# Expert-mixing accumulators: one PSUM pair for all prompt tiles with an early copy-out, and the freed pair used for dot-product outputs

A Trainium2 kernel in raw Bass, reviewed for correctness before it was run.

## The reference

~~~python
import functools
import jax, jax.numpy as jnp
from jax import lax
import numpy as np
D_MODEL = 1024
BATCH = 1
SEQ = 512
DEPTH = 1
DEC_BATCH = 8
DEC_SEQ = 1
PAST_LEN = 2048
PAGE_SIZE = 128
HEAD_DIM = 64
HEADS_A = 8
DILATED_CONFIGS = ((128, 1), (512, 4), (2048, 16))
WINDOW_A = 2048
HEADS_B = 8
KV_HEADS_B = 2
GROUP_B = HEADS_B // KV_HEADS_B
WINDOW_B = 128
BLOCK = 128
ROPE_THETA = 10000.0
NORM_EPS = 1e-6
NEG_INF = -1e30
SCALE = HEAD_DIM ** -0.5
WIDTH_A = HEADS_A * HEAD_DIM
WIDTH_B = HEADS_B * HEAD_DIM
KV_WIDTH_B = KV_HEADS_B * HEAD_DIM
IN_WIDTHS = (WIDTH_A, WIDTH_A, WIDTH_A, WIDTH_B, KV_WIDTH_B, KV_WIDTH_B, D_MODEL, D_MODEL)
D_IN = sum(IN_WIDTHS)
SPLIT_POINTS = tuple(int(v) for v in np.cumsum(IN_WIDTHS)[:-1])
N_KEYS = 128
N_EXPERTS = N_KEYS * N_KEYS
PEER_HEADS = 8
PEER_TOPK = 16
PEER_HALF = 128
PEER_QUERY_DIM = 2 * PEER_HALF
PEER_CHUNK = 128
kernel_name = 'hybrid_dilated_swa_peer_step'
def rms_norm(x, g):
    xf = x.astype(jnp.float32)
    y = xf * lax.rsqrt(jnp.mean(xf * xf, axis=-1, keepdims=True) + NORM_EPS)
    return (y * g.astype(jnp.float32)).astype(x.dtype)
def rotary(x, pos):
    inv = ROPE_THETA ** (-jnp.arange(0, HEAD_DIM, 2, dtype=jnp.float32) / HEAD_DIM)
    ang = pos.astype(jnp.float32)[:, None] * inv[None, :]
    cos, sin = jnp.cos(ang)[:, None, :], jnp.sin(ang)[:, None, :]
    x1, x2 = jnp.split(x.astype(jnp.float32), 2, axis=-1)
    return jnp.concatenate([x1 * cos - x2 * sin, x2 * cos + x1 * sin], axis=-1).astype(x.dtype)
def masked_softmax(s, mask, sink):
    s = jnp.where(mask, s, NEG_INF)
    m = s.max(axis=-1)
    if sink is not None:
        m = jnp.maximum(m, sink)
    e = jnp.exp(s - m[..., None])
    denom = e.sum(axis=-1)
    if sink is not None:
        denom = denom + jnp.exp(sink - m)
    return e / denom[..., None], m + jnp.log(denom)
def band_attention(q, k, v, window, sink):
    n, L, kvh, g, dh = q.shape
    nb = -(-L // BLOCK)
    pad = nb * BLOCK - L
    qb = jnp.pad(q, ((0, 0), (0, pad), (0, 0), (0, 0), (0, 0))).reshape(n, nb, BLOCK, kvh, g, dh)
    kp = jnp.pad(k, ((0, 0), (BLOCK, pad), (0, 0), (0, 0))).reshape(n, nb + 1, BLOCK, kvh, dh)
    vp = jnp.pad(v, ((0, 0), (BLOCK, pad), (0, 0), (0, 0))).reshape(n, nb + 1, BLOCK, kvh, dh)
    kw = jnp.concatenate([kp[:, :-1], kp[:, 1:]], axis=2)
    vw = jnp.concatenate([vp[:, :-1], vp[:, 1:]], axis=2)
    s = jnp.einsum('nbqkgd,nbckd->nbkgqc', qb, kw, preferred_element_type=jnp.float32) * SCALE
    a = jnp.arange(BLOCK)[:, None]
    c = jnp.arange(2 * BLOCK)[None, :]
    off = BLOCK + a - c
    kpos = jnp.arange(nb)[:, None, None] * BLOCK + c[None] - BLOCK
    mask = ((off >= 0) & (off <= window))[None] & (kpos >= 0)
    p, lse = masked_softmax(s, mask[None, :, None, None], sink)
    o = jnp.einsum('nbkgqc,nbckd->nbqkgd', p.astype(vw.dtype), vw, preferred_element_type=jnp.float32)
    o = o.reshape(n, nb * BLOCK, kvh, g, dh)[:, :L].astype(q.dtype)
    lse = lse.transpose(0, 1, 4, 2, 3).reshape(n, nb * BLOCK, kvh, g)[:, :L]
    return o, lse
def gathered_attention(q, kc, vc, idx, sink):
    valid = idx >= 0
    safe = jnp.maximum(idx, 0)
    kg = jnp.take(kc, safe, axis=1)
    vg = jnp.take(vc, safe, axis=1)
    s = jnp.einsum('nskgd,nsjkd->nskgj', q, kg, preferred_element_type=jnp.float32) * SCALE
    p, lse = masked_softmax(s, valid[None, :, None, None, :], sink)
    o = jnp.einsum('nskgj,nsjkd->nskgd', p.astype(vg.dtype), vg, preferred_element_type=jnp.float32)
    return o.astype(q.dtype), lse
def to_strided(x, d):
    n, L = x.shape[:2]
    rest = x.shape[2:]
    return x.reshape(n, L // d, d, *rest).swapaxes(1, 2).reshape(n * d, L // d, *rest)
def from_strided(x, d):
    nd, Ld = x.shape[:2]
    rest = x.shape[2:]
    n = nd // d
    return x.reshape(n, d, Ld, *rest).swapaxes(1, 2).reshape(n, Ld * d, *rest)
def combine_by_denominator(outs, lses):
    w = jax.nn.softmax(jnp.stack(lses).astype(jnp.float32), axis=0)
    o = jnp.einsum('cnshg,cnshgd->nshgd', w, jnp.stack(outs).astype(jnp.float32))
    return o.astype(outs[0].dtype)
def prompt_mixers(qa, ka, va, qb, kb, vb, sink):
    s = qa.shape[1]
    outs, lses = [], []
    for window, dil in DILATED_CONFIGS:
        o, lse = band_attention(to_strided(qa, dil), to_strided(ka, dil), to_strided(va, dil),
                                window // dil, None)
        outs.append(from_strided(o, dil))
        lses.append(from_strided(lse, dil))
    oa = combine_by_denominator(outs, lses)
    ob, _ = band_attention(qb, kb, vb, WINDOW_B, sink[:, :, None])
    keep_a = min(WINDOW_A, s)
    keep_b = min(WINDOW_B, s)
    state = (ka[:, s - keep_a:], va[:, s - keep_a:], kb[:, s - keep_b:], vb[:, s - keep_b:])
    return oa, ob, state
def sample_mixers(qa, ka, va, qb, kb, vb, sink, ck_a, cv_a, ck_b, cv_b):
    s = qa.shape[1]
    kca = jnp.concatenate([ck_a, ka], axis=1)
    vca = jnp.concatenate([cv_a, va], axis=1)
    qi_a = ck_a.shape[1] + jnp.arange(s)
    outs, lses = [], []
    for window, dil in DILATED_CONFIGS:
        idx = qi_a[:, None] - dil * jnp.arange(window // dil + 1)[None, :]
        o, lse = gathered_attention(qa, kca, vca, idx, None)
        outs.append(o)
        lses.append(lse)
    oa = combine_by_denominator(outs, lses)
    kcb = jnp.concatenate([ck_b, kb], axis=1)
    vcb = jnp.concatenate([cv_b, vb], axis=1)
    qi_b = ck_b.shape[1] + jnp.arange(s)
    idx_b = qi_b[:, None] - jnp.arange(WINDOW_B + 1)[None, :]
    ob, _ = gathered_attention(qb, kcb, vcb, idx_b, sink)
    ma, mb = kca.shape[1], kcb.shape[1]
    keep_a = min(WINDOW_A, ma)
    keep_b = min(WINDOW_B, mb)
    state = (kca[:, ma - keep_a:], vca[:, ma - keep_a:], kcb[:, mb - keep_b:], vcb[:, mb - keep_b:])
    return oa, ob, state
def peer(xn, w_q, sub_keys, u_tab, v_tab):
    t = xn.shape[0]
    q = (xn @ w_q).reshape(t, PEER_HEADS, 2, PEER_HALF)
    s = jnp.einsum('thpc,pnc->thpn', q, sub_keys, preferred_element_type=jnp.float32)
    top_s, top_i = lax.top_k(s, PEER_TOPK)
    cand_s = (top_s[:, :, 0, :, None] + top_s[:, :, 1, None, :]).reshape(t, PEER_HEADS, PEER_TOPK ** 2)
    cand_e = (top_i[:, :, 0, :, None] * N_KEYS + top_i[:, :, 1, None, :]).reshape(t, PEER_HEADS, PEER_TOPK ** 2)
    best_s, best_j = lax.top_k(cand_s, PEER_TOPK)
    experts = jnp.take_along_axis(cand_e, best_j, axis=-1).reshape(t, PEER_HEADS * PEER_TOPK)
    gates = jax.nn.softmax(best_s, axis=-1).reshape(t, PEER_HEADS * PEER_TOPK)
    pad = (-t) % PEER_CHUNK
    nc = (t + pad) // PEER_CHUNK
    xp = jnp.pad(xn, ((0, pad), (0, 0))).reshape(nc, PEER_CHUNK, D_MODEL)
    ep = jnp.pad(experts, ((0, pad), (0, 0))).reshape(nc, PEER_CHUNK, PEER_HEADS * PEER_TOPK)
    gp = jnp.pad(gates, ((0, pad), (0, 0))).reshape(nc, PEER_CHUNK, PEER_HEADS * PEER_TOPK)
    def expert_block(args):
        xb, eb, gb = args
        u = jnp.take(u_tab, eb, axis=0)
        act = jax.nn.gelu(jnp.einsum('cd,ced->ce', xb, u, preferred_element_type=jnp.float32),
                          approximate=False)
        v = jnp.take(v_tab, eb, axis=0)
        out = jnp.einsum('ce,ced->cd', (gb * act).astype(v.dtype), v, preferred_element_type=jnp.float32)
        return out.astype(xb.dtype)
    out = lax.map(expert_block, (xp, ep, gp))
    return out.reshape(nc * PEER_CHUNK, D_MODEL)[:t]
def trunk_layer(x, pos, mix_fn, g_mix, w_in, w_a, w_b, w_o, g_ffn, w_pq, sub_keys, u_tab, v_tab):
    n, s, _ = x.shape
    xn = rms_norm(x, g_mix)
    z = xn @ w_in
    qa, ka, va, qb, kb, vb, ga, gb = jnp.split(z, SPLIT_POINTS, axis=-1)
    qa = rotary(qa.reshape(n, s, HEADS_A, HEAD_DIM), pos).reshape(n, s, HEADS_A, 1, HEAD_DIM)
    ka = rotary(ka.reshape(n, s, HEADS_A, HEAD_DIM), pos)
    va = va.reshape(n, s, HEADS_A, HEAD_DIM)
    qb = rotary(qb.reshape(n, s, HEADS_B, HEAD_DIM), pos).reshape(n, s, KV_HEADS_B, GROUP_B, HEAD_DIM)
    kb = rotary(kb.reshape(n, s, KV_HEADS_B, HEAD_DIM), pos)
    vb = vb.reshape(n, s, KV_HEADS_B, HEAD_DIM)
    oa, ob, state = mix_fn(qa, ka, va, qb, kb, vb)
    ya = oa.reshape(n, s, WIDTH_A) @ w_a
    yb = ob.reshape(n, s, WIDTH_B) @ w_b
    merged = jax.nn.sigmoid(ga) * ya + jax.nn.sigmoid(gb) * yb
    h = x + merged @ w_o
    hn = rms_norm(h, g_ffn)
    y = h + peer(hn.reshape(n * s, D_MODEL), w_pq, sub_keys, u_tab, v_tab).reshape(n, s, D_MODEL)
    return y, state
def setup_inputs(seed: int = 0) -> dict:
    key = jax.random.key(seed)
    ks = jax.random.split(key, 20)
    def nrm(k, shape, scale):
        return jax.random.normal(k, shape, jnp.float32) * scale
    win_a = min(WINDOW_A, PAST_LEN)
    win_b = min(WINDOW_B, PAST_LEN)
    return {
        'x_prompt': nrm(ks[0], (BATCH, SEQ, D_MODEL), 1.0),
        'x_sample': nrm(ks[1], (DEC_BATCH, DEC_SEQ, D_MODEL), 1.0),
        'cache_a_k': nrm(ks[2], (DEPTH, DEC_BATCH, win_a, HEADS_A, HEAD_DIM), 1.0),
        'cache_a_v': nrm(ks[3], (DEPTH, DEC_BATCH, win_a, HEADS_A, HEAD_DIM), 1.0),
        'cache_b_k': nrm(ks[4], (DEPTH, DEC_BATCH, win_b, KV_HEADS_B, HEAD_DIM), 1.0),
        'cache_b_v': nrm(ks[5], (DEPTH, DEC_BATCH, win_b, KV_HEADS_B, HEAD_DIM), 1.0),
        'norm_mix': 1.0 + nrm(ks[6], (DEPTH, D_MODEL), 0.1),
        'w_in': nrm(ks[7], (DEPTH, D_MODEL, D_IN), D_MODEL ** -0.5),
        'w_branch_a': nrm(ks[8], (DEPTH, WIDTH_A, D_MODEL), WIDTH_A ** -0.5),
        'w_branch_b': nrm(ks[9], (DEPTH, WIDTH_B, D_MODEL), WIDTH_B ** -0.5),
        'w_out': nrm(ks[10], (DEPTH, D_MODEL, D_MODEL), D_MODEL ** -0.5),
        'sink_b': nrm(ks[11], (DEPTH, HEADS_B), 0.5),
        'norm_ffn': 1.0 + nrm(ks[12], (DEPTH, D_MODEL), 0.1),
        'w_peer_q': nrm(ks[13], (DEPTH, D_MODEL, PEER_HEADS * PEER_QUERY_DIM), D_MODEL ** -0.5),
        'peer_sub_keys': nrm(ks[14], (DEPTH, 2, N_KEYS, PEER_HALF), PEER_HALF ** -0.5),
        'peer_u': nrm(ks[15], (DEPTH, N_EXPERTS, D_MODEL), D_MODEL ** -0.5),
        'peer_v': nrm(ks[16], (DEPTH, N_EXPERTS, D_MODEL), 0.5),
        'norm_final': 1.0 + nrm(ks[17], (D_MODEL,), 0.1),
    }
def reference(x_prompt, x_sample, cache_a_k, cache_a_v, cache_b_k, cache_b_v, norm_mix, w_in,
              w_branch_a, w_branch_b, w_out, sink_b, norm_ffn, w_peer_q, peer_sub_keys, peer_u,
              peer_v, norm_final):
    pos_p = jnp.arange(x_prompt.shape[1])
    pos_s = PAST_LEN + jnp.arange(x_sample.shape[1])
    hp, hs = x_prompt, x_sample
    new_p = ([], [], [], [])
    new_s = ([], [], [], [])
    for l in range(DEPTH):
        weights = (norm_mix[l], w_in[l], w_branch_a[l], w_branch_b[l], w_out[l], norm_ffn[l],
                   w_peer_q[l], peer_sub_keys[l], peer_u[l], peer_v[l])
        sink = sink_b[l].astype(jnp.float32).reshape(KV_HEADS_B, GROUP_B)
        hp, st_p = trunk_layer(hp, pos_p, functools.partial(prompt_mixers, sink=sink), *weights)
        hs, st_s = trunk_layer(hs, pos_s,
                               functools.partial(sample_mixers, sink=sink, ck_a=cache_a_k[l],
                                                 cv_a=cache_a_v[l], ck_b=cache_b_k[l],
                                                 cv_b=cache_b_v[l]),
                               *weights)
        for lst, arr in zip(new_p, st_p):
            lst.append(arr)
        for lst, arr in zip(new_s, st_s):
            lst.append(arr)
    y_prompt = rms_norm(hp, norm_final)
    y_sample = rms_norm(hs, norm_final)
    a_k_p, a_v_p, b_k_p, b_v_p = [jnp.stack(lst) for lst in new_p]
    a_k_s, a_v_s, b_k_s, b_v_s = [jnp.stack(lst) for lst in new_s]
    return (y_prompt, y_sample, a_k_p, a_v_p, b_k_p, b_v_p, a_k_s, a_v_s, b_k_s, b_v_s)
_drawn_inputs = setup_inputs
def setup_inputs(seed=0):
    import zlib
    import numpy as np
    out = dict(_drawn_inputs(seed))
    spreads = {}
    factors = {'sink_b': 7.301}
    for name, (base, spread) in spreads.items():
        noise = np.random.default_rng([zlib.crc32(name.encode()), seed]).standard_normal(out[name].shape)
        drawn = base * np.exp(spread * noise) if base else spread * noise
        out[name] = __import__('jax').numpy.asarray(drawn.astype(out[name].dtype))
    for name, factor in factors.items():
        out[name] = (out[name] * factor).astype(out[name].dtype)
    return out
~~~

## The kernel before

This version passed the check below.

Parts that the change does not touch are left out, as marked.

~~~python
import numpy as np
import concourse.bass as bass
from concourse import mybir
from contextlib import ExitStack
P = 128
D = 1024
KO = D // P
SEQ, DEC, PAST = 512, 8, 2048
TILES = SEQ // P
SAMPLE = TILES
ALL = TILES + 1
HD, HA, HB, KVB = 64, 8, 8, 2
NH = HA + HB
WA, WB, WK = HA * HD, HB * HD, KVB * HD
QA, KA, VA, QB, KB, VB = 0, WA, 2 * WA, 3 * WA, 3 * WA + WB, 3 * WA + WB + WK
ZW = 3 * WA + WB + 2 * WK
D_IN = ZW + 2 * D
SCALE = HD ** -0.5
NEG = -1e30
EPS = 1e-6
CHUNK = 512
NK, PH, TOPK = 128, 8, 16
SLOTS = PH * TOPK
RECTS = [(0, 1, 16), (1, 1, 8), (2, 2, 5), (4, 4, 3), (8, 8, 1)]
assert all(any(a0 <= a < a0 + na and b < nb for a0, na, nb in RECTS)
           for a in range(TOPK) for b in range(TOPK) if (a + 1) * (b + 1) <= TOPK)
RECTS_AT = [(a, na, nb, sum(m * n for _, m, n in RECTS[:i])) for i, (a, na, nb) in enumerate(RECTS)]
CAND = sum(m * n for _, m, n in RECTS)
LOW = -3e38
FAR = 96
QUAD = 4
GATES = 4 * ALL
SLOT0, LAG = 29, 5
G = 2
R = P // G
NHEADS = TILES * PH
UQ = (TILES * SLOTS + DEC) // QUAD
TILE_Q = SLOTS // QUAD
SQ = 124
S0 = SQ * QUAD
RANK = {0: 0, 1: 1, 2: 2, SAMPLE: 3, 3: 4}
def prompt_slot(s):
    return s if s < S0 else s - DEC if s >= S0 + DEC else None
def asked(p):
    return p if p < S0 else p + DEC
def asked_q(p):
    return asked(p * QUAD) // QUAD
HELD_FROM = {t: max(t * TILE_Q, 38) for t in range(1, TILES)}
LAGS_FIRST = {"query": 0, "query_out": 0, "score": 1, "score_out": 1, "lists": 2, "sums": 3, "pick": 4, "spread": 5, "weigh": 5,
              "index": 6}
LAGS = {"query": 0, "query_out": 0, "score": 1, "score_out": 1, "lists": 3, "sums": 4, "pick": 5, "spread": 6, "weigh": 7, "index": 8}
def head_at(t, h):
    if t == 0:
        return (24, 27, 31, 34, 38, 41, 44, 46)[h]
    return SLOT0 + {1: 20, 2: 51, 3: 75, SAMPLE: 99}[t] + {1: 4, SAMPLE: 2}.get(t, 3) * h
def slot_of(i):
    return i if i < 18 else 17 + (i - 17) // 2 if i < 23 else i - 3
def layout():
    plan = [[] for _ in range(SLOT0 + UQ + LAG + 7)]
    def put(x, *piece):
        plan[x].append(piece)
    for q in range(UQ + LAG + 1):
        put(SLOT0 + q, "quad", q)
    for i in range(TILES * NH):
        x = i if i < NH else (25, 26, 26, 27, 27, 28, 28, 28)[i - NH] if i < NH + 8 else SLOT0 + slot_of(i - NH - 8)
        t, hd = divmod(i, NH)
        if hd == 0 and t == 0:
            put(x, "gate", 0)
# ... lines 69 to 74 left out
        elif hd == 0:
            put(x if t > 1 else 21, "turned", t)
            put(x if t > 1 else NH, "post", t - 1)
            put(x if t > 1 else 24, "first", t)
        if hd == HA + 1:
# ... lines 80 to 130 left out
PLAN = layout()
BIG = ("gate", "branches", "out", "query")
USES = {"gate": 1, "gate_sum": 1, "turned": 4, "post": 2, "sample_soft": 2, "sample_turn": 1, "sample_back": 1, "branches": 2, "merged": 2, "out": 1,
# ... lines 134 to 148 left out
FIRST = {"quad": 0, "gelu": 1, "turn_w": 1, "wq": 2.5, "diag": 1, "index": 1, "square": 1}
ATT = ("first", "att", "end")
CHAIN = ("square", "norm", "hidden", "query", "query_out", "score", "score_out", "lists", "sums", "pick")
# ... lines 152 to 160 left out
PE_PLAN = [tensor_order(pieces, beside(x, pieces)) for x, pieces in enumerate(PLAN)]
PLAN = [other_order(x, pieces, beside(x, pieces)) for x, pieces in enumerate(PLAN)]
MISC = {}
# ... lines 164 to 168 left out
BATCHES = ((0,), (1,), (2, SAMPLE, 3))
BATCH = {t: i for i, ts in enumerate(BATCHES) for t in ts}
MIX_ORDER = {t: i for i, t in enumerate((0, 1, 2, SAMPLE, 3))}
# ... lines 172 to 180 left out
UR, VR = 8, 12
WIDER_U, WIDER_V, WIDEST_V = 44 * QUAD, 56 * QUAD, 80 * QUAD
# ... lines 183 to 188 left out
U_AT, U_FILL, U_OLD = ring(TILES * SLOTS + DEC, u_buffer)
V_AT, V_FILL, V_OLD = ring(TILES * SLOTS + DEC, v_buffer)
def hybrid_step_kernel(nc, x_p, x_s, cak, cav, cbk, cbv, g_mix, w_in, w_a, w_b, w_o, sink, g_ffn, w_pq, subk,
# ... lines 192 to 194 left out
    ALU, ACT, AX = mybir.AluOpType, mybir.ActivationFunctionType, mybir.AxisListType
    q_scratch = nc.dram_tensor("q_scratch", (DEC, WA + WB), f32).ap()
    g_scratch = nc.dram_tensor("g_scratch", (DEC, 2 * D), f32).ap()
    with ExitStack() as ctx:
        def sb(name, shape, dt=f32):
            return ctx.enter_context(nc.sbuf_tensor(name, shape, dt))
        KTW, KBTW = (WA // P) * SEQ, KVB * SEQ
        arena = sb("arena", [P, ALL * ZW + KTW + KBTW])
        GT = sb("GT", [P, ALL, 2 * D])
        WR = sb("WR", [P, 16 * D])
        XS = sb("XS", [P, KO * ALL * P])
        PP = sb("PP", [P, 2 * D])
        GF = sb("GF", [P, 2 * D])
# ... lines 208 to 226 left out
        WM = sb("WM", [P, DEC, DEC])
# ... lines 228 to 235 left out
        Z = arena[:, 0:ALL * ZW].rearrange("p (t n) -> p t n", t=ALL)
        KT = arena[:, ALL * ZW:ALL * ZW + KTW].rearrange("p (c n) -> p c n", c=WA // P)
        KBT = arena[:, ALL * ZW + KTW:ALL * ZW + KTW + KBTW].rearrange("p (g n) -> p g n", g=KVB)
# ... lines 239 to 241 left out
        O = arena[:, SAMPLE * ZW + D:SAMPLE * ZW + 2 * D]
        KD = arena[:, SAMPLE * ZW + 2 * D:SAMPLE * ZW + 2 * D + 4 * HD]
# ... lines 244 to 251 left out
        KVW = 3 * WA + 2 * WK
        SA = WR[:, 8 * D:16 * D]
# ... lines 254 to 266 left out
        gate_b = [GT[:, t, D:2 * D] for t in range(TILES)] + [Z[:, 2, D:2 * D]]
        hidden, resid = gate_a, gate_b
        w_q0 = GT[:, SAMPLE, :].rearrange("p (k n) -> p k n", k=KO)
        wide = [WR[:, j * 2 * D:(j + 1) * 2 * D] for j in range(4)] + [arena[:, ALL * ZW:ALL * ZW + 2 * D], PP[:, :]]
# ... lines 271 to 280 left out
        U = [XS[:, (2 + j) * D:(3 + j) * D] for j in range(3)] + [Z[:, 0, 0:D]]
        U += [hidden[0], resid[0], hidden[1], O]
        V = [WR[:, (8 + j) * D:(9 + j) * D] for j in range(8)]
        V += [oT_2d[2], oT_2d[3], hidden[2], resid[1]]
        diag = [Z[:, j // 2, QB + j % 2 * 4 * R:QB + (j % 2 + 1) * 4 * R].rearrange("p (s c) -> p s c", s=4) for j in range(4)]
        eVu = [Z[:, t, 2 * D:2 * D + SLOTS].bitcast(u32) for t in range(2)]
        hbc = [WR[:, j * D:(j + 1) * D] for j in range(DEC)]
        yjunk = [Z[:, c, VA:VA + CHUNK] for c in range(2)]
        ss, std, rstd = stats[:, 0:5], stats[:, 5:10], stats[:, 10:15]
        nm, den, rden, es = stats[:, 16:32], stats[:, 32:48], stats[:, 48:64], stats[:, 64:72]
        hss, hstd, hrstd = stats[:, 72:73], stats[:, 73:74], stats[:, 74:75]
        yss, ysum, ystd, yrstd = stats[:, 76:78], stats[:, 78:79], stats[:, 79:80], stats[:, 80:81]
        gsum, grec = stats[:, 82:84], stats[:, 84:86]
        nm_s, den_s, rden_s, es_s = stats[:, 86:88], stats[:, 88:90], stats[:, 92:94], stats[0:64, 94:95]
        epsc = stats[:, 90:91]
        pair = ctx.enter_context(nc.psum_tensor("bank0", [P, 2 * CHUNK], f32))
        bank = [pair[:, 0:CHUNK], pair[:, CHUNK:2 * CHUNK]]
        bank += [ctx.enter_context(nc.psum_tensor(f"bank{i}", [P, CHUNK], f32)) for i in range(2, 8)]
        held = pair[:, :]
        acc = [bank[6:8], bank[2:4]]
        S = {}
        def sem(name):
            S[name] = ctx.enter_context(nc.semaphore(name))
            return S[name]
        full = [sem(f"full{i}") for i in range(8)]
        free = [sem(f"free{i}") for i in range(8)]
        for n in ("const_in", "w_in0", "w_in1", "ab_in0", "ab_in1", "out_in0", "out_in1", "wq0_in", "gffn_in", "gfin_in",
                  "x_zero", "copies", "stat", "std", "rstd", "rot", "rot_s", "probs", "pv", "onorm", "merged",
                  "dve", "kvzero", "q_out", "kv_in0", "kv_in1", "q_in0", "q_in1", "v_in0", "v_in1", "v_in2",
                  "qk", "sP", "sE", "sW", "sO", "sB", "sT", "sZ", "hn", "hstat", "hstd", "u_used", "v_used", "gelu", "w", "diag",
                  "ystat", "ysum", "ystd", "gexp_in", "gexp", "chosen", "listed", "gated", "y_ready",
                  "id_in", "es_in", "es_out", "es_in_s", "es_out_s", "sg", "swm", "tT", "kd", "eps", "g_out", "ga_in", "gb_in",
                  "eV", "vi", "wS", "sel", "copies_b", "held"):
            sem(n)
        y_out = [sem(f"y_out{t}") for t in range(ALL)]
        stored = [sem(f"stored{t}") for t in range(TILES)]
        x_in = [sem(f"x_in{t}") for t in range(ALL)]
        u_landed = [sem(f"u_landed{j}") for j in range(UR)]
        wq_in = [sem(f"wq_in{h}") for h in range(PH)]
        x_again_in = [sem(f"x_again{t}") for t in range(ALL)]
        v_landed = [sem(f"v_landed{j}") for j in range(VR)]
        block = ctx.enter_context(nc.Block())
        w_in_v = w_in.rearrange("(k p) n -> p k n", p=P)
        w_a_v = w_a.rearrange("(k p) n -> p k n", p=P)
        w_b_v = w_b.rearrange("(k p) n -> p k n", p=P)
        w_o_v = w_o.rearrange("(k p) n -> p k n", p=P)
        w_pq_v = w_pq.rearrange("(k p) n -> p k n", p=P)
        CHUNK_AT = [QA, KA, VA, QB] + [ZW + c * CHUNK for c in range(4)]
        CONSTS = 16 * 14
        Z_ORDER = (SAMPLE, 0, 1, 2, 3)
        def misc_bank(*item):
            return 4 + MISC[item] % 2
        def filled(eng, *item):
            eng.wait_ge(full[misc_bank(*item)], MISC0 + MISC[item] // 2 + 1)
            return bank[misc_bank(*item)]
        def emptied(eng, *item):
            eng.wait_ge(free[misc_bank(*item)], MISC0 + MISC[item] // 2 + 1)
        def nth(t, hd):
            return 5 + 8 * t + hd // 2
        def turn_at(t, hd):
            return (2 + hd % 2, 5 + hd // 2) if t == 0 else (2, 13 + NH * (t - 1) + hd)
        def values_at(t, br):
            return (6 + br, 9 * (1 - br)) if t == 0 else (3, 13 + 2 * (t - 1) + br)
        @block.sync
        def _(sp):
# ... lines 346 to 438 left out
            def answer(t):
                sp.wait_ge(S["y_ready"], RANK[t] + 1)
                sp.dma_start(y_p[t * P:(t + 1) * P, :], resid[t]).then_inc(y_out[t], 16)
            keys(2)
            filled(sp, "gate", 4, 0)
# ... lines 444 to 513 left out
            answer(2)
            sp.wait_ge(S["y_ready"], RANK[SAMPLE] + 1)
            sp.dma_start(y_s, resid[SAMPLE][0:DEC, :]).then_inc(y_out[SAMPLE], 16)
            answer(3)
            for t in range(ALL):
# ... lines 519 to 524 left out
        def _(pool):
# ... lines 526 to 552 left out
            def fetch_u(s):
# ... lines 554 to 556 left out
                elif p is not None and p % TOPK == 0:
                    pool.wait_ge(S["chosen"], p // TOPK + 1)
                if s == 0:
                    filled(pool, "out", 0, 1, 0)
                if U_OLD[s] is not None:
                    pool.wait_ge(S["u_used"], U_OLD[s] + 1)
                elif U_AT[s] == 4:
                    pool.wait_ge(S["u_used"], SLOTS)
                elif U_AT[s] == 5:
                    pool.wait_ge(y_out[0], 16)
                elif U_AT[s] == 6:
                    pool.wait_ge(S["held"], 1)
                elif U_AT[s] == 7:
                    emptied(pool, "post", TILES - 1, 0)
# ... lines 571 to 573 left out
            def fetch_v(s):
# ... lines 575 to 583 left out
                elif V_AT[s] == 10 and V_OLD[s] is None:
                    pool.wait_ge(S["held"], 2)
                elif V_AT[s] == 11 and V_OLD[s] is None:
                    pool.wait_ge(y_out[1], 16)
# ... lines 588 to 601 left out
        def _(act):
# ... lines 603 to 615 left out
            for c in range(4):
                act.wait_ge(full[2 + SAMPLE], 2 + 2 * c)
                nc.scalar.activation(part, bank[2 + SAMPLE][:, :], ACT.Copy).then_inc(free[2 + SAMPLE], 1)
                for m in (0, SAMPLE, 1, 2, 3):
                    n = P if m < TILES else DEC
# ... lines 621 to 632 left out
            def turn_out(t, hd):
# ... lines 634 to 636 left out
                if hd >= 2 or t:
                    act.wait_ge(S["pv"], NH * t + hd - 1)
                nc.scalar.activation(PrT[:, hd % 2, 0:n], bank[i][:, 0:n], ACT.Copy).then_inc(free[i], 1)
            def gelu(n):
                if n >= 4:
                    act.wait_ge(S["wS"], n - 3)
                act.wait_ge(S["u_used"], asked(TOPK * n + TOPK - 1) + 1)
                nc.scalar.activation(gelus[:, n % 4, :], dots[:, n % 4, :], ACT.Gelu).then_inc(S["gelu"], 1)
            def regroup(dst, src, done):
# ... lines 646 to 649 left out
            for pieces in PLAN:
                for stage, *at in pieces:
                    if stage == "quad" and at[0] == SQ + 2:
                        act.wait_ge(S["u_used"], S0 + DEC)
                        nc.scalar.activation(sdots[:, 1, :], sdots[:, 0, :], ACT.Gelu).then_inc(S["sg"], 1)
                    elif stage == "gelu":
                        gelu(at[0])
                    elif stage == "spread":
                        t, h = at
                        n = PH * t + h
                        act.wait_ge(S["chosen"], n + 1)
                        if n >= 2:
                            act.wait_ge(S["vi"], n - 1)
# ... lines 663 to 720 left out
                    elif stage == "sample_back":
                        act.wait_ge(S["sO"], DEC)
                        nc.scalar.activation(sOb[0:64, :], bank[6][0:64, :], ACT.Copy).then_inc(S["sB"], 1)
                        nc.scalar.activation(sOb[64:P, 3 * P:4 * P], bank[6][64:P, 0:WK], ACT.Copy).then_inc(S["sB"], 1)
                    elif stage == "merged":
                        n = P if at[0] < TILES else DEC
                        evac(mT[at[0]][:, 0:4, 0:n], "merged", at[0], 0, cols=n)
                        evac(mT[at[0]][:, 4:8, 0:n], "merged", at[0], 1, cols=n)
                    elif stage == "square":
# ... lines 730 to 732 left out
                        if t == 1:
                            filled(act, "query", 0, PH - 1, 0)
                        nc.scalar.activation(hidden[t] if t >= 2 else XS[:, 0:D], resid[t], ACT.Square, accum_out=hss).then_inc(S["hstat"], 1)
                        act.wait_ge(S["hstat"], t + 1)
                        nc.scalar.activation(hstd, hss, ACT.Sqrt, bias=epsc, scale=1.0 / D).then_inc(S["hstd"], 1)
# ... lines 738 to 740 left out
                    elif stage == "rows":
                        filled(act, "query", SAMPLE, PH - 1, 0)
                        for c in range(2):
                            b = filled(act, "rows", at[0], c)
                            nc.scalar.activation(hbc[at[0]][:, c * CHUNK:(c + 1) * CHUNK], b[:, :], ACT.Copy)\
                                .then_inc(free[misc_bank("rows", at[0], c)], 1)
                    elif stage == "query_out":
                        t, h = at
                        evac(qpT[:, h % 2, :, :], "query", t, h, 0, blocks=2)
                    elif stage == "score_out":
                        t, h = at
                        n = PH * t + h
                        if n >= 2:
                            act.wait_ge(S["listed"], n - 1)
                        evac(Ssc[:, h % 2, :, :], "score", t, h, 0, blocks=2)
                    elif stage == "pick":
                        n, h = PH * at[0] + at[1], at[1]
                        act.wait_ge(S["gexp_in"], n + 1)
                        nc.scalar.activation(gexp[:, h % 2, :], gexp[:, h % 2, :], ACT.Exp, accum_out=gsum[:, h % 2:h % 2 + 1])\
                            .then_inc(S["gexp"], 1)
                    elif stage == "finish" and at[1] == 0:
                        t = at[0]
                        n, b = (P if t < TILES else DEC), acc[t % 2]
                        act.wait_ge(S["v_used"], (S0 + DEC) // G if t == SAMPLE else (asked(SLOTS * t + SLOTS - 1) + 1) // G)
                        for c in range(2):
                            nc.scalar.activation(yjunk[c][0:n, :], b[c][0:n, :], ACT.Square,
                                                 accum_out=yss[0:n, c:c + 1]).then_inc(S["ystat"], 1)
                    elif stage == "finish" and at[1] == 1:
                        n = P if at[0] < TILES else DEC
                        act.wait_ge(S["ysum"], RANK[at[0]] + 1)
                        nc.scalar.activation(ystd[0:n, :], ysum[0:n, :], ACT.Sqrt, bias=epsc[0:n, :], scale=1.0 / D)\
                            .then_inc(S["ystd"], 1)
        @block.tensor
        def _(pe):
            pe.wait_ge(S["id_in"], 32)
            def transpose_x(m):
                pe.wait_ge(x_in[m], 16)
                for half in range(2):
                    if m:
                        pe.wait_ge(free[half], m)
                    for k in range(4):
                        col = (4 * half + k) * P
                        last = nc.tensor.transpose(bank[half][:, k * P:(k + 1) * P], GT[:, m, col:col + P], ident[:, :])
                    last.then_inc(full[half], 1)
            def sample_part(b, w):
# ... lines 786 to 800 left out
            for c in range(4):
                pe.wait_ge(S[f"w_in{c % 2}"], 16 * (c // 2 + 1 + c % 2))
                pe.wait_ge(free[2 + SAMPLE], 1 + 2 * c)
                sample_part(bank[2 + SAMPLE], w_ring[c % 2]).then_inc(full[2 + SAMPLE], 1)
                for m in range(TILES):
                    pe.wait_ge(free[2 + m], 1 + c)
# ... lines 807 to 835 left out
            def turn(t, hd):
                lo, hi = span(t, hd)
                pe.wait_ge(S["probs"], t * NH + hd + 1)
                i, use = turn_at(t, hd)
                pe.wait_ge(free[i], use)
# ... lines 841 to 843 left out
            def values(t, hd):
# ... lines 845 to 852 left out
                for k in range(hi - lo):
                    last = nc.tensor.matmul(bank[i][:, h * HD:(h + 1) * HD], PrT[:, hd % 2, k * P:(k + 1) * P],
                                            Z[:, lo + k, at:at + HD], start=(k == 0), stop=(k == hi - lo - 1))
                last.then_inc(S["pv"], 1)
            def sampled(b):
# ... lines 858 to 862 left out
                g, j = divmod(b, 4)
                for c in range(3):
                    nc.tensor.matmul(bank[6][32 * g:32 * g + 32, :], sPT[:, c, g, 32 * j:32 * j + 32], v[:, c * WA:(c + 1) * WA],
                                     start=(j == 0 and c == 0), stop=(j == 3 and c == 2), skip_group_check=True)
                for c in range(2):
                    last = nc.tensor.matmul(bank[6][64 + 32 * g:96 + 32 * g, 0:WK], sPT[:, 3 + c, g, 32 * j:32 * j + 32],
                                            v[:, 3 * WA + c * WK:3 * WA + (c + 1) * WK],
                                            start=(j == 0 and c == 0), stop=(j == 3 and c == 1), skip_group_check=True)
                last.then_inc(S["sO"], 1)
            def quad(q):
                v = q - LAG - 1
                if not 0 <= v < UQ:
                    return
                p = prompt_slot(QUAD * v)
                t = SAMPLE if p is None else p // SLOTS
                b, n = acc[t % 2], (P if t < TILES else DEC)
                if v == SQ if p is None else p % SLOTS == 0:
                    if t == 0:
                        pe.wait_ge(free[6], 11)
                        pe.wait_ge(free[7], 1)
                    elif t == 1:
                        pe.wait_ge(free[2], 13 + NH * (TILES - 1))
                        pe.wait_ge(free[3], 13 + 2 * (TILES - 1))
                    else:
                        pe.wait_ge(S["y_ready"], t - 1)
                    emptied(pe, "out", t, 0, 0)
                    emptied(pe, "out", t, 1, 0)
                    for c in range(2):
                        nc.tensor.matmul(b[c][0:n, :], ident[0:n, 0:n], resid[t][0:n, c * CHUNK:(c + 1) * CHUNK],
                                         start=True, stop=False, skip_group_check=True)
                if t == SAMPLE:
                    pe.wait_ge(S["swm"], 1)
                    for j in range(QUAD):
                        s = QUAD * v + j
                        pe.wait_ge(v_landed[V_AT[s]], 16 * V_FILL[s])
                        for c in range(2):
                            last = nc.tensor.matmul(b[c][0:n, :], WM[:, s - S0, :], V[V_AT[s]][:, c * CHUNK:(c + 1) * CHUNK],
                                                    start=False, stop=s == S0 + DEC - 1, skip_group_check=True)
                        if j % G == G - 1:
                            last.then_inc(S["v_used"], 1)
                    return
                pe.wait_ge(S["diag"], p // QUAD + 1)
                for first in range(0, QUAD, G):
                    for j in range(G):
                        s = QUAD * v + first + j
                        pe.wait_ge(v_landed[V_AT[s]], 16 * V_FILL[s])
                    for c in range(2):
                        for j in range(G):
                            s = QUAD * v + first + j
                            last = nc.tensor.matmul(b[c][R * j:R * j + R, :], diag[p // QUAD % 4][:, s % 4, :],
                                                    V[V_AT[s]][:, c * CHUNK:(c + 1) * CHUNK],
                                                    start=False, stop=prompt_slot(s) % SLOTS >= SLOTS - G, skip_group_check=True)
                    last.then_inc(S["v_used"], 1)
            for pieces in PE_PLAN:
                for stage, *at in pieces:
# ... lines 918 to 1062 left out
                    elif stage == "sample_turn_lists":
                        pe.wait_ge(S["gated"], ALL * PH)
                        for i, src in enumerate((eF, gate_all[:, SAMPLE % 2, :])):
                            b, landed = take("sample_turn_lists", i)
                            nc.tensor.transpose(b[:, 0:P], src, ident[:, :]).then_inc(landed, 1)
        @block.vector
        def _(dve):
            V_ = nc.vector
            marks = [0]
            def mark(ins):
                ins.then_inc(S["dve"], 1)
                marks[0] += 1
            def settle():
# ... lines 1076 to 1093 left out
            def rotate(t):
                dve.wait_ge(free[2 + t], 5 if t < TILES else 9)
                n = P if t < TILES else DEC
                for src, heads in ((QA, 2 * HA), (QB, HB + KVB)):
# ... lines 1098 to 1100 left out
                    H = HD // 2
# ... lines 1102 to 1123 left out
            def normalise(t, br):
                hs = slice(8 * br, 8 * br + 8)
                if br:
                    for i in range(2):
                        dve.wait_ge(free[i], nth(t, NH - 2 + i) + 1)
                    mark(V_.tensor_tensor(es, nm[:, 8:16], nsink[:, :], ALU.subtract))
                    settle()
# ... lines 1131 to 1134 left out
                else:
                    dve.wait_ge(S["probs"], NH * t + 8)
                    if t:
                        filled(dve, "post", t - 1, 0)
                        filled(dve, "post", t - 1, 1)
                mark(V_.reciprocal(rden[:, hs], den[:, hs]))
                settle()
                dve.wait_ge(S["pv"], NH * t + 8 * br + 8)
                i, _ = values_at(t, br)
                V_.tensor_tensor(O[:, br * CHUNK:(br + 1) * CHUNK].rearrange("p (h d) -> p h d", d=HD),
                                 bank[i][:, :].rearrange("p (h d) -> p h d", d=HD),
                                 rden[:, hs].unsqueeze(2).to_broadcast([P, 8, HD]), ALU.mult).then_inc(S["onorm"], 1)
                dve.wait_ge(S["onorm"], 2 * t + br + 1)
                dve.sem_inc(free[i], 1)
# ... lines 1149 to 1183 left out
            def sample_norm():
# ... lines 1185 to 1189 left out
                settle()
                V_.tensor_scalar(sP[:, 0:384], sP[:, 0:384], rden_s[0:64, 0:1], None, ALU.mult).then_inc(S["sW"], 1)
                V_.tensor_scalar(sP[:, 384:640], sP[:, 384:640], rden_s[0:64, 1:2], None, ALU.mult).then_inc(S["sW"], 1)
            def sample_own():
                b = filled(dve, "sample_back", 0)
# ... lines 1195 to 1227 left out
            def lists(t, h):
                emptied(dve, "score", t, h, 0)
                settle()
                best16([(Ssc[:, h % 2, c, :], topv[:, h % 2, c, :], topi[:, h % 2, c, :]) for c in range(2)])
                V_.tensor_copy(topif[:, h % 2, :, :], topi[:, h % 2, :, :]).then_inc(S["listed"], 1)
            def sums(t, h):
                n = PH * t + h
                dve.wait_ge(S["listed"], n + 1)
                dve.nop(nofuse=True)
                mark(V_.tensor_scalar(topif[:, h % 2, 0, :], topif[:, h % 2, 0, :], float(NK), None, ALU.mult))
# ... lines 1238 to 1249 left out
                if n >= 2:
                    dve.wait_ge(S["gated"], n - 1)
                V_.tensor_tensor(gexp[:, h % 2, :], best[:, h % 2, :], best[:, h % 2, 0:1].to_broadcast([P, TOPK]), ALU.subtract)\
                    .then_inc(S["gexp_in"], 1)
            def pick(t, h):
                settle()
# ... lines 1256 to 1259 left out
                settle()
                mark(V_.tensor_tensor(eq[:, :, :], eq[:, :, :], ce[:, h % 2:h % 2 + 1, :].to_broadcast([P, TOPK, CAND]), ALU.mult))
                settle()
                mark(V_.tensor_reduce(eF[:, h * TOPK:(h + 1) * TOPK], eq[:, :, :], AX.X, ALU.add))
                settle()
                if t < TILES:
                    if t >= 2:
                        dve.wait_ge(S["u_used"], SLOTS * (t - 2) + TOPK * (h + 1))
                    V_.tensor_copy(e_all[:, t % 2, h * TOPK:(h + 1) * TOPK], eF[:, h * TOPK:(h + 1) * TOPK]).then_inc(S["chosen"], 1)
            def weigh(t, h):
                n = PH * t + h
                dve.wait_ge(S["gexp"], n + 1)
                mark(V_.reciprocal(grec[:, h % 2:h % 2 + 1], gsum[:, h % 2:h % 2 + 1]))
                settle()
                V_.tensor_scalar(gate_all[:, t % 2, h * TOPK:(h + 1) * TOPK], gexp[:, h % 2, :], grec[:, h % 2:h % 2 + 1], None,
                                 ALU.mult).then_inc(S["gated"], 1)
            def hold(t):
                for i in range(2):
                    emptied_scores = nth(TILES - 1, NH - 2 + i) + 1
                    dve.wait_ge(free[i], emptied_scores)
                dve.wait_ge(S["u_used"], HELD_FROM[t] * QUAD)
                V_.tensor_copy(held, hidden[t]).then_inc(S["held"], 1)
                dve.wait_ge(S["held"], t)
            def quad(q):
                if q in HELD_FROM.values():
                    hold(q // TILE_Q)
                for j in range(QUAD):
                    s = q * QUAD + j
                    if q >= UQ:
                        break
                    u = U[U_AT[s]]
                    dve.wait_ge(u_landed[U_AT[s]], 16 * U_FILL[s])
                    p = prompt_slot(s)
                    if p is not None:
                        row = held if q >= HELD_FROM[1] else hidden[q // TILE_Q]
                        V_.scalar_tensor_tensor(u, u, 1.0, row, ALU.mult, ALU.mult,
                                                accum_out=dots[:, p // TOPK % 4, p % TOPK:p % TOPK + 1]).then_inc(S["u_used"], 1)
                    else:
                        b = s - S0
                        emptied(dve, "rows", b, 0)
                        emptied(dve, "rows", b, 1)
                        V_.scalar_tensor_tensor(u, u, 1.0, hbc[b], ALU.mult, ALU.mult,
                                                accum_out=sdots[:, 0, b:b + 1]).then_inc(S["u_used"], 1)
                if q == SQ + 3:
                    dve.wait_ge(S["sg"], 1)
                    dve.wait_ge(S["tT"], 2)
                    dve.wait_ge(S["eps"], 2)
                    V_.tensor_tensor(WM[:, :, :].rearrange("p a b -> p (a b)")[:, 0:64:9], sdots[:, 1, :], gateT[:, :], ALU.mult)\
                        .then_inc(S["swm"], 1)
            def index(t, h):
                n = PH * t + h
# ... lines 1311 to 1314 left out
            def weights(n):
                dve.wait_ge(S["gelu"], n + 1)
                dve.wait_ge(S["gated"], n + 1)
                h = n % PH
                V_.tensor_tensor(gelus[:, n % 4, :], gelus[:, n % 4, :], gate_all[:, n // PH % 2, h * TOPK:(h + 1) * TOPK], ALU.mult)\
                    .then_inc(S["w"], 1)
            def diagonals(n, j):
                v = 4 * n + j
                dve.wait_ge(S["wS"], n + 1)
                if v >= 4:
                    dve.wait_ge(S["v_used"], (asked(QUAD * (v - 3) - 1) + 1) // G)
                V_.tensor_tensor(diag[v % 4], idG[:, :].unsqueeze(1).to_broadcast([P, 4, R]),
                                 wS[:, n % 2, 4 * j:4 * j + 4].unsqueeze(2).to_broadcast([P, 4, R]), ALU.mult)\
                    .then_inc(S["diag"], 1)
            late_head = [piece for piece in PLAN[SLOT0 - 1] if piece[0] == "att"][-1]
            for pieces in PLAN:
                for stage, *at in pieces:
# ... lines 1332 to 1368 left out
                    elif stage == "branches":
# ... lines 1370 to 1375 left out
                        for br, g in enumerate((ga, gb)):
                            b = filled(dve, "branches", t, c, br)
                            V_.tensor_tensor(g, g, b[0:n, :], ALU.mult).then_inc(free[misc_bank("branches", t, c, br)], 1)
                        emptied(dve, "branches", t, c, 0)
                        emptied(dve, "branches", t, c, 1)
                        V_.tensor_tensor(ga, ga, gb, ALU.add).then_inc(S["merged"], 1)
                    elif stage == "out":
# ... lines 1383 to 1385 left out
                        b = filled(dve, "out", t, c, 0)
                        r = resid[t][0:n, c * CHUNK:(c + 1) * CHUNK]
                        V_.tensor_tensor(r, r, b[0:n, :], ALU.add).then_inc(free[misc_bank("out", t, c, 0)], 1)
                    elif stage == "norm":
# ... lines 1390 to 1394 left out
                        settle()
                        V_.scalar_tensor_tensor(hidden[t], resid[t], hrstd, gffn, ALU.mult, ALU.mult).then_inc(S["hn"], 1)
                    elif stage == "lists":
                        lists(*at)
                    elif stage == "sums":
                        sums(*at)
                    elif stage == "pick":
                        pick(*at)
                    elif stage == "weigh":
                        weigh(*at)
                    elif stage == "sample_turn_lists":
                        for i, dst in enumerate((idxT, gateT)):
                            b = filled(dve, "sample_turn_lists", i)
                            V_.tensor_copy(dst[:, :], b[:, 0:DEC]).then_inc(S["tT"], 1)
                    elif stage == "finish" and at[1] == 1:
                        t = at[0]
                        n = P if t < TILES else DEC
                        dve.wait_ge(S["ystat"], 2 * RANK[t] + 2)
                        V_.tensor_tensor(ysum[0:n, :], yss[0:n, 0:1], yss[0:n, 1:2], ALU.add).then_inc(S["ysum"], 1)
                    elif stage == "finish" and at[1] == 2:
                        t = at[0]
                        n, b = (P if t < TILES else DEC), acc[t % 2]
                        dve.wait_ge(S["ystd"], RANK[t] + 1)
                        if t == 0:
                            dve.wait_ge(S["gfin_in"], 16)
                        mark(V_.reciprocal(yrstd[0:n, :], ystd[0:n, :]))
                        settle()
                        for c in range(2):
                            ins = V_.scalar_tensor_tensor(resid[t][0:n, c * CHUNK:(c + 1) * CHUNK], b[c][0:n, :], yrstd[0:n, :],
                                                          gfin[0:n, c * CHUNK:(c + 1) * CHUNK], ALU.mult, ALU.mult)
                            ins.then_inc(S["y_ready"], 1) if c else mark(ins)
_INS = ['x_prompt', 'x_sample', 'cache_a_k', 'cache_a_v', 'cache_b_k', 'cache_b_v', 'norm_mix', 'w_in', 'w_branch_a',
        'w_branch_b', 'w_out', 'sink_b', 'norm_ffn', 'w_peer_q', 'peer_sub_keys', 'peer_u', 'peer_v', 'norm_final']
_OUTS = [(1, SEQ, D), (DEC, 1, D), (1, 1, SEQ, HA, HD), (1, 1, SEQ, HA, HD), (1, 1, P, KVB, HD), (1, 1, P, KVB, HD),
         (1, DEC, PAST, HA, HD), (1, DEC, PAST, HA, HD), (1, DEC, P, KVB, HD), (1, DEC, P, KVB, HD)]
def _tables():
    t, s = np.arange(P)[:, None], np.arange(P)[None, :]
    def count_a(off, near):
        n = (near & (off <= 128)).astype(int) + (off % 4 == 0) + (off % 16 == 0)
        return np.where(off >= 0, n, 0)
    def bias(n):
        return np.where(n > 0, np.log(np.maximum(n, 1)) / SCALE, NEG)
    a = [bias(count_a(t - s + P * d, True)) for d in (3, 2, 1, 0)]
    b = [bias(((t - s + P * d >= 0) & (t - s + P * d <= 128)).astype(int)) for d in (1, 0)]
# ... lines 1439 to 1455 left out
    sb = np.tile(sb.astype(np.float32), (DEC * HB, 1))
    return {"masks": masks, "rope": rope.reshape(P, -1), "sbias": sb, "ident": np.eye(P, dtype=np.float32),
            "iota": np.arange(CAND, dtype=np.float32)}
def kernel(**inputs):
# ... lines 1460 to 1465 left out
    for name, a in named:
        arrays[f"in_{name}_dram"] = a
        args.append(nc.dram_tensor(f"in_{name}_dram", a.shape, _mybir.dt.from_np(a.dtype), kind="ExternalInput").ap())
    for i, shape in enumerate(_OUTS):
        args.append(nc.dram_tensor(f"out_{i}_dram", shape, _mybir.dt.float32, kind="ExternalOutput").ap())
# ... lines 1471 to 1480 left out
~~~

## The change

All four prompt tiles now accumulate their expert outputs in banks 6 and 7. ScalarE copies each finished tile into `resid[t]`, so that TensorE can begin the next tile without waiting for the final norm. Banks 2 and 3 then stay free for most of the expert phase. VectorE writes every second discarded elementwise product there (`aside`) instead of back over the `u` row, and the sample tile takes the pair for its own accumulation afterwards. The final scaling now runs in place on `resid[t]`.

~~~diff
--- before.py
+++ after.py
@@ -44,8 +44,9 @@
 def asked(p):
     return p if p < S0 else p + DEC
 def asked_q(p):
     return asked(p * QUAD) // QUAD
+ASIDE = (38 * QUAD, SQ * QUAD)
 HELD_FROM = {t: max(t * TILE_Q, 38) for t in range(1, TILES)}
 LAGS_FIRST = {"query": 0, "query_out": 0, "score": 1, "score_out": 1, "lists": 2, "sums": 3, "pick": 4, "spread": 5, "weigh": 5,
               "index": 6}
 LAGS = {"query": 0, "query_out": 0, "score": 1, "score_out": 1, "lists": 3, "sums": 4, "pick": 5, "spread": 6, "weigh": 7, "index": 8}
@@ -293,12 +294,13 @@
         gsum, grec = stats[:, 82:84], stats[:, 84:86]
         nm_s, den_s, rden_s, es_s = stats[:, 86:88], stats[:, 88:90], stats[:, 92:94], stats[0:64, 94:95]
         epsc = stats[:, 90:91]
         pair = ctx.enter_context(nc.psum_tensor("bank0", [P, 2 * CHUNK], f32))
-        bank = [pair[:, 0:CHUNK], pair[:, CHUNK:2 * CHUNK]]
-        bank += [ctx.enter_context(nc.psum_tensor(f"bank{i}", [P, CHUNK], f32)) for i in range(2, 8)]
-        held = pair[:, :]
-        acc = [bank[6:8], bank[2:4]]
+        pair2 = ctx.enter_context(nc.psum_tensor("bank2", [P, 2 * CHUNK], f32))
+        bank = [a[:, c * CHUNK:(c + 1) * CHUNK] for a in (pair, pair2) for c in range(2)]
+        bank += [ctx.enter_context(nc.psum_tensor(f"bank{i}", [P, CHUNK], f32)) for i in range(4, 8)]
+        held, aside = pair[:, :], pair2[:, :]
+        acc = [bank[6:8]] * TILES + [bank[2:4]]
         S = {}
         def sem(name):
             S[name] = ctx.enter_context(nc.semaphore(name))
             return S[name]
@@ -307,9 +309,9 @@
         for n in ("const_in", "w_in0", "w_in1", "ab_in0", "ab_in1", "out_in0", "out_in1", "wq0_in", "gffn_in", "gfin_in",
                   "x_zero", "copies", "stat", "std", "rstd", "rot", "rot_s", "probs", "pv", "onorm", "merged",
                   "dve", "kvzero", "q_out", "kv_in0", "kv_in1", "q_in0", "q_in1", "v_in0", "v_in1", "v_in2",
                   "qk", "sP", "sE", "sW", "sO", "sB", "sT", "sZ", "hn", "hstat", "hstd", "u_used", "v_used", "gelu", "w", "diag",
-                  "ystat", "ysum", "ystd", "gexp_in", "gexp", "chosen", "listed", "gated", "y_ready",
+                  "ystat", "ysum", "y_copied", "ystd", "gexp_in", "gexp", "chosen", "listed", "gated", "y_ready",
                   "id_in", "es_in", "es_out", "es_in_s", "es_out_s", "sg", "swm", "tT", "kd", "eps", "g_out", "ga_in", "gb_in",
                   "eV", "vi", "wS", "sel", "copies_b", "held"):
             sem(n)
         y_out = [sem(f"y_out{t}") for t in range(ALL)]
@@ -759,10 +761,13 @@
                         nc.scalar.activation(gexp[:, h % 2, :], gexp[:, h % 2, :], ACT.Exp, accum_out=gsum[:, h % 2:h % 2 + 1])\
                             .then_inc(S["gexp"], 1)
                     elif stage == "finish" and at[1] == 0:
                         t = at[0]
-                        n, b = (P if t < TILES else DEC), acc[t % 2]
+                        n, b = (P if t < TILES else DEC), acc[t]
                         act.wait_ge(S["v_used"], (S0 + DEC) // G if t == SAMPLE else (asked(SLOTS * t + SLOTS - 1) + 1) // G)
+                        for c in range(2):
+                            nc.scalar.activation(resid[t][0:n, c * CHUNK:(c + 1) * CHUNK], b[c][0:n, :], ACT.Copy)\
+                                .then_inc(S["y_copied"], 1)
                         for c in range(2):
                             nc.scalar.activation(yjunk[c][0:n, :], b[c][0:n, :], ACT.Square,
                                                  accum_out=yss[0:n, c:c + 1]).then_inc(S["ystat"], 1)
                     elif stage == "finish" and at[1] == 1:
@@ -874,18 +879,17 @@
                 if not 0 <= v < UQ:
                     return
                 p = prompt_slot(QUAD * v)
                 t = SAMPLE if p is None else p // SLOTS
-                b, n = acc[t % 2], (P if t < TILES else DEC)
+                b, n = acc[t], (P if t < TILES else DEC)
                 if v == SQ if p is None else p % SLOTS == 0:
                     if t == 0:
                         pe.wait_ge(free[6], 11)
                         pe.wait_ge(free[7], 1)
-                    elif t == 1:
-                        pe.wait_ge(free[2], 13 + NH * (TILES - 1))
-                        pe.wait_ge(free[3], 13 + 2 * (TILES - 1))
+                    elif t == SAMPLE:
+                        pe.wait_ge(S["u_used"], ASIDE[1])
                     else:
-                        pe.wait_ge(S["y_ready"], t - 1)
+                        pe.wait_ge(S["y_copied"], 2 * t)
                     emptied(pe, "out", t, 0, 0)
                     emptied(pe, "out", t, 1, 0)
                     for c in range(2):
                         nc.tensor.matmul(b[c][0:n, :], ident[0:n, 0:n], resid[t][0:n, c * CHUNK:(c + 1) * CHUNK],
@@ -1279,8 +1283,17 @@
                     dve.wait_ge(free[i], emptied_scores)
                 dve.wait_ge(S["u_used"], HELD_FROM[t] * QUAD)
                 V_.tensor_copy(held, hidden[t]).then_inc(S["held"], 1)
                 dve.wait_ge(S["held"], t)
+            def product(s, u):
+                if s % 2 or not ASIDE[0] <= s < ASIDE[1]:
+                    return u
+                if s == ASIDE[0]:
+                    dve.wait_ge(free[2], 13 + NH * (TILES - 1))
+                    dve.wait_ge(free[3], 13 + 2 * (TILES - 1))
+                else:
+                    dve.wait_ge(S["u_used"], s - 1)
+                return aside
             def quad(q):
                 if q in HELD_FROM.values():
                     hold(q // TILE_Q)
                 for j in range(QUAD):
@@ -1291,9 +1304,9 @@
                     dve.wait_ge(u_landed[U_AT[s]], 16 * U_FILL[s])
                     p = prompt_slot(s)
                     if p is not None:
                         row = held if q >= HELD_FROM[1] else hidden[q // TILE_Q]
-                        V_.scalar_tensor_tensor(u, u, 1.0, row, ALU.mult, ALU.mult,
+                        V_.scalar_tensor_tensor(product(s, u), u, 1.0, row, ALU.mult, ALU.mult,
                                                 accum_out=dots[:, p // TOPK % 4, p % TOPK:p % TOPK + 1]).then_inc(S["u_used"], 1)
                     else:
                         b = s - S0
                         emptied(dve, "rows", b, 0)
@@ -1412,16 +1425,17 @@
                         dve.wait_ge(S["ystat"], 2 * RANK[t] + 2)
                         V_.tensor_tensor(ysum[0:n, :], yss[0:n, 0:1], yss[0:n, 1:2], ALU.add).then_inc(S["ysum"], 1)
                     elif stage == "finish" and at[1] == 2:
                         t = at[0]
-                        n, b = (P if t < TILES else DEC), acc[t % 2]
+                        n, b = (P if t < TILES else DEC), acc[t]
                         dve.wait_ge(S["ystd"], RANK[t] + 1)
                         if t == 0:
                             dve.wait_ge(S["gfin_in"], 16)
                         mark(V_.reciprocal(yrstd[0:n, :], ystd[0:n, :]))
                         settle()
                         for c in range(2):
-                            ins = V_.scalar_tensor_tensor(resid[t][0:n, c * CHUNK:(c + 1) * CHUNK], b[c][0:n, :], yrstd[0:n, :],
+                            r = resid[t][0:n, c * CHUNK:(c + 1) * CHUNK]
+                            ins = V_.scalar_tensor_tensor(r, r, yrstd[0:n, :],
                                                           gfin[0:n, c * CHUNK:(c + 1) * CHUNK], ALU.mult, ALU.mult)
                             ins.then_inc(S["y_ready"], 1) if c else mark(ins)
 _INS = ['x_prompt', 'x_sample', 'cache_a_k', 'cache_a_v', 'cache_b_k', 'cache_b_v', 'norm_mix', 'w_in', 'w_branch_a',
         'w_branch_b', 'w_out', 'sink_b', 'norm_ffn', 'w_peer_q', 'peer_sub_keys', 'peer_u', 'peer_v', 'norm_final']
~~~

## The check

The check is the build for the chip, then a run in the instruction-level simulator with its race detector on. The run must end, and the outputs must be finite and agree with the reference within bounds. The ways it can end:

A. it passes
B. a data race: two accesses to the same memory (SBUF, PSUM or DRAM) that nothing orders, a PSUM bank conflict among them
C. a semaphore race: a wait that different increments can meet, or an increment or clear that is not ordered with a wait and can change what the wait sees
D. deadlock or hang: instructions wait on each other for ever, whether the build finds the cycle, the simulator stops, or the run times out
E. NaN or inf turns up in an output or on the way
F. wrong values: finite, but they differ from the reference by more than the check allows
G. a read of memory that was never written or still holds another tile's data, or an access out of bounds
H. the build refuses the kernel: no space, an operand or instruction that the hardware rules do not allow, or a check of the builder such as low-precision accumulation
I. the chip stops the program with an error

## The review, before the run

**Banks 6 and 7 between prompt tiles (least trust).** `acc = [bank[6:8]] * TILES + [bank[2:4]]` gives consecutive prompt tiles the same two banks.

ScalarE's `finish` step 0 issues four instructions per tile:
- `Copy` of b[0], then of b[1], each incrementing `y_copied`;
- `Square` of b[0], then of b[1], each incrementing `ystat`.

Both squares still read `b[c][0:n, :]`, which is PSUM.

For tiles 1 to 3 TensorE waits `pe.wait_ge(S["y_copied"], 2 * t)`. The finish order is 0, 1, 2, SAMPLE, 3, so the counts are 2, 4 and 6 after tiles 0, 1 and 2. The wait for tile t is therefore met exactly when the second copy of tile t-1 completes. At that moment neither square has finished. TensorE then issues `nc.tensor.matmul(b[c][0:n, :], ident..., start=True)`, first into bank 6 and then into bank 7, while ScalarE is still to read both.

Possible other orderings of the square before that write:
- `emptied(pe, "out", t, ...)` concerns VectorE's much earlier release of banks 4/5 in the `out` stage.
- The `diag` wait comes after the seeding matmul. For tile 1 it depends on `gelu` of group 8, whose dots finish at quad 35, while tile 0's last V quad (v = 31) runs at q = 37. That chain lies before the squares.
- `ystat` is awaited only by VectorE, and nothing TensorE visibly waits on before v = 32 (q = 38) follows from it.
- Attention heads end at `SLOT0 + 36`, so no attention handshake falls between.

The same holds at v = 64 and v = 96. ScalarE's PSUM read and TensorE's PSUM write of the same bytes are unordered. They would also overlap in time, since the wait releases TensorE just as ScalarE starts the square of b[0]. The Trainium skill's PSUM page says two engines on one bank and quadrant at once is a collision, reads included. The old code alternated pairs and waited for `y_ready`, which follows the squares, so it did not have this hole. Squaring `resid[t]` after the copies, or making TensorE wait on `ystat`, would close it.

**`aside`, banks 2 and 3.** Even slots from 152 to 494 write it. For s > 152, `u_used >= s - 1` means slot s-2 has completed, so successive writes are ordered. The first write waits for `free[2]` and `free[3]` at the counts TensorE previously used. `free[3]` is incremented by VectorE itself in `normalise`, so a tile-3 `normalise` placed after quad 38 would hang. The last attention head is at `SLOT0 + 36`, which makes that unlikely, but the exact placement is not shown.

**Sample accumulator.** TensorE waits `u_used >= 496`, so every `aside` write has completed. The sample slots 496–503 and prompt slots from 504 write `u`, not `aside`. Safe.

**`resid[t]`.** Its seeding matmul precedes the last `v_used`, which ScalarE awaits before copying. VectorE's in-place scaling follows `ystd`, which follows `ysum` and `ystat`, both later than the copies in ScalarE's queue. Reuse as U[5] or V[11] still waits for `y_out`. Safe.

**Operands.** The product instruction reads one PSUM tensor (`held`) and one SBUF tensor, and writes fp32 PSUM. `held` already spanned two banks in the passing version. The PSUM total is still eight banks. Safe.

**Numerics.** The copy is fp32 and the formula is unchanged. An overwritten bank would spoil `yss`, but the race is reported first.

Chances: A 4%, B 85%, C 1%, D 5%, E 1%, F 2%, G 1%, H 1%, I 0%.

Forecast: B

## The result

The version failed with a data race.

~~~text
PsumBankConflict: PSUM bank conflict (core 0): PE WRITE(bank6) and the earlier Activation READ(bank6) both use PSUM bank 6, partitions 0-31, and nothing orders them: the earlier instruction is Activation instruction #370 and engine PE is only synchronized with Activation instructions through #369. Two engines may not access one 2048-byte PSUM bank within the same 32-partition quadrant at the same time, reads included and whether or not their bytes overlap (here partitions 0-127 on Activation and 0-127 on PE): the bank is one single-ported RAM per partition and the hardware does not arbitrate. On trn2 the NEFF runs to completion and NRT reports TRAINIUM_NC_ERROR_TYPE_PSUM_COLLISION (NRT_EXEC_COMPLETED_WITH_ERR, code 1004), a colliding read can return corrupted data and a colliding Activation or DVE write is mostly dropped; measured for every pairing of a PE write, an Activation read or write and a DVE read or write in one block, clean across quadrants and across banks. Order the two with a semaphore wait, or put them on different banks. (neuron-cc's scheduler fences such pairs, in a pass concourse does not run; Tile serializes the accesses to each PSUM bank.)
Prior Instruction I-5900 : ACT Activation out=[dt.float32@arena_set+1024:[[14592, 128], [1, 512]], dt.float32@stats_set+76:[[96, 128], [1, 1]]] in=[dt.float32@bank6_set:[[512, 128], [1, 512]], 0, 1, 0] func=ActivationFunctionType.Square  update:S[ystat]++1
Current Instruction I-8771 :  PE Matmult wait:S[free5]>=42 out=[dt.float32@bank6_set:[[512, 128], [1, 512]]] in=[dt.float32@GT_set+3072:[[10240, 128], [1, 512]], dt.float32@ident_set:[[128, 128], [1, 128]]] start_tensor_calc=True stop_tensor_calc=False tile_size=(128, 128) tile_position=(0, 0) 
~~~

## The repair

A later version passed the same check. Against the failing version:

~~~diff
--- before.py
+++ after.py
@@ -762,19 +762,21 @@
                             .then_inc(S["gexp"], 1)
                     elif stage == "finish" and at[1] == 0:
                         t = at[0]
                         n, b = (P if t < TILES else DEC), acc[t]
                         act.wait_ge(S["v_used"], (S0 + DEC) // G if t == SAMPLE else (asked(SLOTS * t + SLOTS - 1) + 1) // G)
                         for c in range(2):
                             nc.scalar.activation(resid[t][0:n, c * CHUNK:(c + 1) * CHUNK], b[c][0:n, :], ACT.Copy)\
                                 .then_inc(S["y_copied"], 1)
                         for c in range(2):
-                            nc.scalar.activation(yjunk[c][0:n, :], b[c][0:n, :], ACT.Square,
+                            if c == 0:
+                                act.wait_ge(S["y_copied"], 2 * RANK[t] + 2)
+                            nc.scalar.activation(yjunk[c][0:n, :], resid[t][0:n, c * CHUNK:(c + 1) * CHUNK], ACT.Square,
                                                  accum_out=yss[0:n, c:c + 1]).then_inc(S["ystat"], 1)
                     elif stage == "finish" and at[1] == 1:
                         n = P if at[0] < TILES else DEC
                         act.wait_ge(S["ysum"], RANK[at[0]] + 1)
                         nc.scalar.activation(ystd[0:n, :], ysum[0:n, :], ACT.Sqrt, bias=epsc[0:n, :], scale=1.0 / D)\
                             .then_inc(S["ystd"], 1)
         @block.tensor
         def _(pe):
             pe.wait_ge(S["id_in"], 32)
~~~

## Why

**The fault.** The change gives all prompt tiles one accumulator pair, `acc = [bank[6:8]] * TILES + [bank[2:4]]`. It then lets TensorE start the next tile on the early copy-out alone: `pe.wait_ge(S["y_copied"], 2 * t)`.

That count covers only part of ScalarE's reading. In `finish` step 0 ScalarE issues, in order, a Copy of b[0], a Copy of b[1], a Square of b[0] and a Square of b[1]. The Copies increment `y_copied`. The Squares increment `ystat`, yet they still read `b[c][0:n, :]`, which is PSUM.

**The message, counted out.**
- TensorE's input is `GT_set+3072`. `resid` is `gate_b`, and `GT[:, t, D:2 * D]` starts at 2048·t + 1024, so 3072 is t = 1, c = 0. This is tile 1's seeding matmul with `ident`, at v = 128 / 4 = 32, which is `quad(38)`.
- The prior instruction is a Square into `arena_set+1024`, which is `yjunk[0]` (VA = 1024), with its accumulator at `stats_set+76`, which is `yss` column 0. It is the c = 0 Square. Tile 0 is the only prompt tile accumulated before tile 1, so the Square belongs to tile 0's `finish`.
- For t = 1 the wait is `y_copied >= 2`, met when tile 0's second Copy completes. "Only synchronized with Activation instructions through #369" fits that Copy, with the c = 0 Square as #370 right behind it.
- The wait printed on the matmul, `S[free5]>=42`, fits the `emptied(pe, "out", t, ...)` lines. They concern the release of banks 4 and 5 and order nothing against the Square.

By the same arithmetic tiles 2 and 3 wait for 4 and 6 and leave the same gap. The run stopped before showing them.

The earlier version alternated two pairs. From tile 2 on, TensorE waited for `y_ready`, which follows `ystd`, `ysum` and `ystat`, and so follows the Squares.

**The repair.** The line that removes the fault changes the Square's input from `b[c][0:n, :]` to `resid[t][0:n, c * CHUNK:(c + 1) * CHUNK]`. The two Copies are then the last reads of the accumulator, so `y_copied >= 2 * t` means what TensorE needs. This is a cure: the unordered PSUM read no longer exists.

The added `act.wait_ge(S["y_copied"], 2 * RANK[t] + 2)` has a different job. The Square now reads SBUF bytes that the preceding Copies on the same engine write, and the wait orders that read after both writes. The counts are 2, 4, 6, 8 and 10 for tiles 0, 1, 2, SAMPLE and 3. It does nothing for the bank conflict. Whether the check passes without it is not run.

VectorE's in-place scaling of `resid[t]` stays safe under the repair. It waits for `ystd`, behind `ysum` and `ystat`, and so for both Squares.

**Not involved.** `aside`, `product`, the merged `bank2` tensor, the sample tile's `u_used` wait and the in-place final scaling are all unchanged in the version that passed.

**Another fix.** Having TensorE wait for `S["ystat"]` at `2 * t` would also order the accesses, at the price of holding it through the Squares. Not run.

**Not settled.** The evidence does not show how far the two accesses overlap in time, nor what values the failing version would have produced.

## On a chip

Yes, if the two accesses overlap in time: the Trainium skill's PSUM page reports that a TensorE write beside a ScalarE read in one bank and quadrant raised `PSUM_COLLISION` (status 1004) on 20 of 20 executes with the two streams overlapping, and that colliding reads mostly return wrong data, near the edge of the overlap even without the error. Here that would spoil `yss` and with it the final scaling of the tile, and a Square that ran late without colliding would also sum the next tile's seed. This rests on that page, the tool message and the code; no chip run is shown.

## The review in hindsight

The forecast and the cause were both right. The deciding step was to list ScalarE's four `finish` instructions with the semaphore each one increments, and then to place the threshold among them: "The wait for tile t is therefore met exactly when the second copy of tile t-1 completes. At that moment neither square has finished." The tool's "only synchronized with Activation instructions through #369", with the Square at #370, is the same cut.

The review also ruled out other orderings before settling: the `emptied` waits on banks 4/5, the `diag` wait that comes after the seed, and `ystat` being awaited only by VectorE. It named squaring `resid[t]` as a fix, which is what the repair does.

Its remark that the accesses "would also overlap in time" assumes that TensorE is already waiting when the count arrives. The lines shown do not establish that, and the verdict does not need it. Its doubt about a hang on `free[3]` is answered by the repaired version, which keeps that wait and passed.

## What to carry to other kernels

When a buffer is released earlier than before, list every instruction that still reads it and check that the semaphore count releasing the next writer lies behind every one of them, not just behind the copy that motivated the change. A PSUM bank handed from one engine to another needs this for reads too, since the Trainium skill's PSUM page counts a read beside a write as a collision. If a later reader is redirected to the copied-out data, order it after the copy, as the repair does with its own wait on `y_copied`.
